# A change to a kernel

A Trainium2 kernel in Tile. Each change is traced through the code before it is run; then its result is given, and at the end why.

## The reference

~~~python
import numpy as np
def setup_inputs():
    batch, seq_len, d_model = (16, 2048, 256)
    return {'w': np.random.randn(d_model).astype(np.float32) * 0.1, 'u': np.random.randn(d_model).astype(np.float32), 'k': np.random.randn(batch, seq_len, d_model).astype(np.float32), 'v': np.random.randn(batch, seq_len, d_model).astype(np.float32)}
def reference(w: np.ndarray, u: np.ndarray, k: np.ndarray, v: np.ndarray) -> np.ndarray:
    batch, seq_len, d_model = k.shape
    output = np.zeros_like(v)
    for b in range(batch):
        aa = np.zeros(d_model, dtype=np.float32)
        bb = np.zeros(d_model, dtype=np.float32)
        pp = np.full(d_model, -1e+38, dtype=np.float32)
        for t in range(seq_len):
            kk = k[b, t, :].copy()
            vv = v[b, t, :].copy()
            ww = u + kk
            qq = np.maximum(pp, ww)
            e1 = np.exp(pp - qq)
            e2 = np.exp(ww - qq)
            output[b, t, :] = (e1 * aa + e2 * vv) / (e1 * bb + e2 + 1e-08)
            ww = pp - w + kk
            qq = np.maximum(ww, kk)
            e1 = np.exp(ww - qq)
            e2 = np.exp(kk - qq)
            aa = e1 * aa + e2 * vv
            bb = e1 * bb + e2
            pp = qq
    return output.astype(np.float32)
import numpy as _np_drawn
_drawn = setup_inputs
def setup_inputs():
    _np_drawn.random.seed(64133007)
    return _drawn()
~~~

## The kernel

This version passes the check below.

~~~python
from contextlib import ExitStack
import concourse.bass as bass
import concourse.tile as tile
from concourse import bass_utils, mybir
from concourse._compat import with_exitstack
F32 = mybir.dt.float32
F32R = mybir.dt.float32r
BF16 = mybir.dt.bfloat16
ALU = mybir.AluOpType
ACT = mybir.ActivationFunctionType
@with_exitstack
def kernel_body(
    ctx: ExitStack,
    tc: tile.TileContext,
    w: bass.AP,
    u: bass.AP,
    k: bass.AP,
    v: bass.AP,
    out: bass.AP,
):
    nc = tc.nc
    K = tc.keep_in_program_order
    PE, DVE, SC, POOL, SP = nc.tensor, nc.vector, nc.scalar, nc.gpsimd, nc.sync
    B, T, Dm = k.shape
    HS = 64
    TC = 2 * HS
    NST = T // TC
    D = 2 * Dm
    NP = 4 * NST
    RING = 12
    LAG = 10
    BYSP = 4
    EARLY = 10
    NK, NV, NVB, NRD, NOT = 8, 8, 2, 2, 3
    RS = 2.0 ** -20
    CAP = 54.0
    BIG = 1e30
    SLOT = 3.9
    LINK = 0.06
    consts = ctx.enter_context(tc.tile_pool(name="consts", bufs=1))
    kpool = ctx.enter_context(tc.tile_pool(name="kpool", bufs=NK))
    vpool = ctx.enter_context(tc.tile_pool(name="vpool", bufs=NV))
    vbpool = ctx.enter_context(tc.tile_pool(name="vbpool", bufs=NVB))
    rpool = ctx.enter_context(tc.tile_pool(name="rpool", bufs=NRD))
    opool = ctx.enter_context(tc.tile_pool(name="opool", bufs=NOT))
    small = ctx.enter_context(tc.tile_pool(name="small", bufs=2))
    psx = ctx.enter_context(tc.tile_pool(name="psx", bufs=1, space=bass.MemoryType.PSUM))
    psn = ctx.enter_context(tc.tile_pool(name="psn", bufs=1, space=bass.MemoryType.PSUM))
    pst = ctx.enter_context(tc.tile_pool(name="pst", bufs=1, space=bass.MemoryType.PSUM))
    pss = ctx.enter_context(tc.tile_pool(name="pss", bufs=1, space=bass.MemoryType.PSUM))
    GE, NE = ALU.is_ge, ALU.not_equal
    def select(ap, cmp, fill, base, cm, pattern):
        K(POOL.affine_select(out=ap, in_=ap, pattern=pattern, compare_op=cmp,
                             fill=fill, base=base, channel_multiplier=cm))
    def matrix(name, dt):
        return consts.tile([128, 128], dt, tag=name, name=name)
    def fill(ap, value):
        K(DVE.memset(ap.bitcast(F32) if ap.dtype == F32R else ap, value))
    def rows_of(x, n):
        c, p = divmod(n, 4)
        return x[4 * p:4 * p + 4, c * TC:(c + 1) * TC, :].rearrange("n t d -> t n d")
    KR, VR, VB = {}, {}, {}
    def load_k(n):
        if n < BYSP:
            KR[n] = vpool.tile([128, 4, Dm], F32, tag="vr", name="kf")
            K(SP.dma_start(out=KR[n], in_=rows_of(k, n)))
        else:
            KR[n] = kpool.tile([128, 4, Dm], F32R, tag="kr", name="kr")
            K(POOL.dma_start(out=KR[n], in_=rows_of(k, n)))
    def load_v(n):
        vr = vpool.tile([128, 4, Dm], F32, tag="vr", name="vr")
        K((SP if n < BYSP else POOL).dma_start(out=vr, in_=rows_of(v, n)))
        VR[n] = vr
    WU = consts.tile([128, 2, Dm], F32R, tag="WU", name="WU")
    def rows_wu(x, g0):
        K(POOL.dma_start(out=WU[g0::32, :, :], in_=bass.AP(
            tensor=x.tensor, offset=x.offset, ap=[[0, (128 - g0 + 31) // 32], [0, 2], list(x.ap[0])])))
    load_k(0)
    rows_wu(w, 0)
    rows_wu(u, 65)
    K(SC.preload_act_table_set("natural_log_exp_and_others"))
    Z = consts.tile([128, D], BF16, tag="Z", name="Z")
    K(DVE.memset(Z, 0.0))
    M1, I1 = matrix("M1", F32), matrix("I1", F32)
    K(DVE.memset(M1, -1.0))
    K(DVE.memset(I1, 0.0))
    idle = pss.tile([128, D], F32, tag="st", name="idle")
    for j in range(10):
        K(PE.matmul(idle, Z[:, 0:128], Z, start=True, stop=True, skip_group_check=True))
    select(M1, GE, 0.0, -1, -1, [[1, 128]])
    select(I1, NE, 1.0, 0, -1, [[1, 128]])
    COf = matrix("COf", F32)
    for h in range(2):
        K(POOL.iota(COf[HS * h:HS * h + HS, :], pattern=[[0, 2], [1, HS]], base=-HS // 2 - h, channel_multiplier=0,
                    allow_small_or_imprecise_dtypes=True))
    for g in (2, 3):
        select(COf, NE, 1.0, -32 * g - 1, 1, [[0, 128]])
    NLE, NLZ, CO = matrix("NLE", F32R), matrix("NLZ", F32R), matrix("CO", F32R)
    K(DVE.tensor_scalar(NLE, M1, 0.5, None, ALU.add))
    for h in range(2):
        fill(NLE[HS * h:HS * h + HS, HS * (1 - h):HS * (2 - h)], 0.0)
    K(DVE.tensor_tensor(NLZ, NLE, I1, ALU.add))
    K(DVE.tensor_copy(CO, COf))
    OH = consts.tile([128, 56], BF16, tag="OH", name="OH")
    fill(OH, 0.0)
    for h in range(2):
        fill(OH[HS * h:HS * h + HS, 22 + h:23 + h], 1.0)
        fill(OH[HS * h:HS * h + 1, 30 + h:31 + h], 1.0)
    Sel = consts.tile([128, 3, 2, 2, 4, 2], F32, tag="Sel", name="Sel")
    fill(Sel, 0.0)
    Lx = matrix("Lx", F32)
    K(POOL.tensor_scalar(Lx, M1, -1.0, None, ALU.mult))
    for h in range(2):
        select(Lx, NE, 1.0, -(HS * h + HS - 1), 1, [[0, 128]])
    SelM = Sel.rearrange("p a h x c i -> p (a h x c i)")
    def make_selector():
        for j, r in ((0, 64), (1, 0), (2, 8)):
            for h in range(2):
                select(Sel[:, j, h], NE, 1.0, -r - h, 1, [[-16, 2], [-2, 4], [-32, 2]])
    mats = {name: matrix(name, BF16) for name in ("Id", "IdN", "L", "LN")}
    def make_matrices():
        for h in range(2):
            fill(Lx[HS * h:HS * h + HS, HS * (1 - h):HS * (2 - h)], 0.0)
        for name, x, s in (("Id", I1, 1.0), ("IdN", I1, RS), ("L", Lx, 1.0), ("LN", Lx, RS)):
            K(DVE.tensor_single_scalar(mats[name], x, s, op=ALU.mult))
    EZR = consts.tile([128, 4, RING, 2, D], BF16, tag="EZR", name="EZR")
    def ez(n):
        return EZR[:, :, n % RING]
    X = psx.tile([128, 2, 2, D], F32, tag="X", name="X")
    def round_k(n):
        kr = kpool.tile([128, 4, Dm], F32R, tag="kr", name="kr")
        K(DVE.tensor_copy(kr, KR[n]))
        KR[n] = kr
    def logs(n, q, a):
        km = KR[n].rearrange("p (i n) d -> p i (n d)", i=2)
        for i in range(2):
            g = 32 * (2 * q + i)
            K(PE.matmul(X[:, a, i, :], CO[g:g + 1 + q, :], WU[g:g + 1 + q].rearrange("p n d -> p (n d)"),
                        start=True, stop=False, tile_position=(g, 0), skip_group_check=True))
        for i in range(2):
            K(PE.matmul(X[:, a, i, :], (NLE, NLZ)[q], km[:, i, :], start=False, stop=True, skip_group_check=True))
    def exps(n, q, a):
        K(SC.activation(ez(n)[:, q], X[:, a], ACT.Exp))
    def cast_v(n):
        vb = vbpool.tile([128, 4, Dm], BF16, tag="vb", name="vb")
        K((DVE if n < EARLY else POOL).tensor_copy(vb, VR.pop(n)))
        VB[n] = vb
    def times_v(n):
        vb = VB.pop(n).rearrange("p (i n) d -> p i (n d)", i=2)
        K(DVE.tensor_mul(ez(n)[:, 2:4], ez(n)[:, 0:2], vb.unsqueeze(1).broadcast_to([128, 2, 2, D])))
    AS, D1, L1, A0, FR, BC, A2 = range(7)
    U_of = [consts.tile([128, 7, 32, 3], F32, tag=f"U{j}", name=f"U{j}") for j in range(2)]
    G_of = [consts.tile([128, 3, 32, 3], F32, tag=f"G{j}", name=f"G{j}") for j in range(2)]
    TB_of = [consts.tile([128, 2, 32, 3], F32, tag=f"TB{j}", name=f"TB{j}") for j in range(2)]
    CB_of = [consts.tile([128, 4, 128], BF16, tag=f"CB{j}", name=f"CB{j}") for j in range(2)]
    AB = consts.tile([128, 2, 32, 3], F32, tag="AB", name="AB")
    st = {}
    def state_start():
        for j in range(2):
            K(POOL.memset(CB_of[j], 0.0))
            K(POOL.memset(U_of[j][:, FR, :, 0:1], -BIG))
            K(POOL.memset(G_of[j][:, :, :, 0:1], 0.0))
        K(POOL.memset(U_of[0][:, D1, :, 0:1], -100.0))
        K(POOL.memset(U_of[0][:, L1, :, 0:1], 0.0))
        K(POOL.memset(TB_of[0][:, :, :, 0:1], 0.0))
    def sums(n):
        c, p = divmod(n, 4)
        if p == 0:
            st[c, "tot"] = pst.tile([128, 256], F32, tag="tot", name="tot")
        t = st[c, "tot"]
        for x in range(2):
            s = 22 - 16 * x - 2 * p
            for j in range(4):
                q, i = divmod(j, 2)
                K(PE.matmul(t[32 * j:32 * j + 32, :], OH[:, s:s + 32], ez(n)[:, 2 * q, i, 256 * x:256 * x + 256],
                            start=p == 0 and x == 0, stop=p == 3 and x == 1,
                            tile_position=(0, 32 * j), skip_group_check=True))
    def copy_sums(c):
        ts = small.tile([128, 256], F32, tag="ts", name="ts")
        K(DVE.tensor_copy(ts, st.pop((c, "tot"))))
        st[c, "ts"] = ts
    def turn(c):
        TS = pss.tile([128, 6, 2, 2, 8], F32, tag="st", name="TS")
        ts = st.pop((c, "ts"))
        for b in range(2):
            K(PE.matmul(TS[:, :, :, b, :], ts[:, 128 * b:128 * b + 128], SelM, start=True, stop=True,
                        skip_group_check=True))
        st[c, "TSp"] = TS
    def copy_turn(c):
        TS = small.tile([128, 6, 32], F32, tag="TS", name="TS")
        K(DVE.tensor_copy(TS, st.pop((c, "TSp")).rearrange("p a x b m -> p a (x b m)")))
        st[c, "TS"] = TS
    def state_logs(c):
        K(SC.activation(U_of[c % 2][:, D1:D1 + 2, :, 1:3],
                        st[c, "TS"][:, 2:6, :].rearrange("p (a h) x -> p a x h", a=2), ACT.Ln))
    def state_frames(c):
        U = U_of[c % 2]
        K(DVE.tensor_tensor(U[:, FR, :, 1:3], U[:, L1, :, 0:2], U[:, L1, :, 1:3], ALU.add))
        flat = [U[:, j].rearrange("p x h -> p (x h)") for j in (AS, FR, D1)]
        K(DVE.tensor_tensor_scan(flat[0], flat[1], flat[2], 0.0, ALU.add, ALU.max))
    def state_offsets(c):
        U = U_of[c % 2]
        K(DVE.tensor_tensor(U[:, BC, :, 1:3], U[:, AS, :, 0:2], U[:, FR, :, 1:3], ALU.add))
        K(DVE.tensor_tensor(U[:, A0, :, 1:3], U[:, AS, :, 1:3], U[:, BC, :, 1:3], ALU.subtract))
        K(DVE.tensor_scalar(U[:, A2, :, 1:3], U[:, BC, :, 1:3], -1.0, -CAP, ALU.mult, ALU.max))
    def state_next(c):
        K(DVE.tensor_copy(U_of[(c + 1) % 2][:, D1:D1 + 2, :, 0], U_of[c % 2][:, AS:L1 + 1:2, :, 2]))
    def state_weights(c):
        K(SC.activation(G_of[c % 2][:, :, :, 1:3], U_of[c % 2][:, 0:7:3, :, 1:3], ACT.Exp, scale=-1.0))
    def state_chain(c):
        G, TB, TS = G_of[c % 2], TB_of[c % 2], st.pop((c, "TS"))
        K(DVE.tensor_mul(TB[:, :, :, 1:3], TS[:, 0:4, :].rearrange("p (a h) x -> p a x h", a=2),
                         G[:, 0, :, 1:3].unsqueeze(1).broadcast_to([128, 2, 32, 2])))
        for a in range(2):
            K(DVE.tensor_tensor_scan(AB[:, a].rearrange("p x h -> p (x h)"), G[:, 1].rearrange("p x h -> p (x h)"),
                                     TB[:, a].rearrange("p x h -> p (x h)"), 0.0, ALU.mult, ALU.add))
    def state_spread(c):
        CB, G = CB_of[c % 2], G_of[c % 2]
        K(DVE.tensor_mul(bass.AP(tensor=CB.tensor, offset=CB.offset, ap=[list(CB.ap[0]), [64, 2], [32, 2], [129, 4], [4, 8]]),
                         AB[:, :, :, 0:2].rearrange("p a (b m) h -> p a h b m", b=4),
                         G[:, 2, :, 1:3].rearrange("p (b m) h -> p h b m", b=4).unsqueeze(1).broadcast_to([128, 2, 2, 4, 8])))
    def state_keep(c):
        K(DVE.tensor_copy(TB_of[(c + 1) % 2][:, :, :, 0], AB[:, :, :, 2]))
    def turn_back(c):
        CT = pss.tile([128, 128], F32, tag="st", name="CT")
        for b in range(4):
            K(PE.matmul(CT, CB_of[c % 2][:, b, :], mats["Id"], start=b == 0, stop=b == 3, skip_group_check=True))
        st[c, "CT"] = CT
    def copy_back(c):
        cb = small.tile([128, 128], BF16, tag="cb", name="cb")
        K(DVE.tensor_copy(cb, st.pop((c, "CT"))))
        st[c, "cb"] = cb
    def inject(c):
        cb = st.pop((c, "cb"))
        r0 = 4 * c % RING
        for q in (1, 0):
            for h in range(2):
                r, x = HS * h + HS - 1, 32 * (2 * q + h)
                K(SP.dma_start(
                    out=EZR[r:r + 1, 2 * (1 - q), r0:r0 + 4, :, :].rearrange("o p i (b x) -> o (p i b) x", b=4),
                    in_=cb[x:x + 32, :]))
    RD, NUM, OT = {}, {}, {}
    def apply(out_tile, n, names, q0):
        for s in range(2):
            for i in range(2):
                for h in range(2):
                    r, o = HS * h, HS * ((h + i) % 2)
                    K(PE.matmul(out_tile[o:o + HS, i, :], mats[names[s]][r:r + HS, r:r + HS],
                                ez(n)[r:r + HS, q0 + s, i, :], start=s == 0, stop=s == 1,
                                tile_position=(r, o), skip_group_check=True))
    def den(n, a):
        apply(X[:, a], n, ("L", "Id"), 0)
    def log_den(n, a):
        rd = rpool.tile([128, 2, D], F32, tag="rd", name="rd")
        K(SC.activation(rd, X[:, a], ACT.Ln, scale=RS))
        RD[n] = rd
    def inverse(n):
        K(SC.activation(RD[n], RD[n], ACT.Exp, scale=-1.0))
    def num(n):
        NUM[n] = psn.tile([128, 2, D], F32, tag="num", name="num")
        apply(NUM[n], n, ("LN", "IdN"), 2)
    def mult(n):
        o = opool.tile([128, 4, Dm], F32, tag="ot", name="ot")
        K(DVE.tensor_mul(o.rearrange("p (i n) d -> p i (n d)", i=2), NUM.pop(n), RD.pop(n)))
        OT[n] = o
    def store(n):
        c, p = divmod(n, 4)
        o = OT.pop(n)
        K(SP.dma_start(out=out[4 * p:4 * p + 2, c * TC:(c + 1) * TC, :].rearrange("n t d -> t n d"), in_=o[:, 0:2, :]))
        for h in range(2):
            t0 = c * TC + HS * (1 - h)
            K(SP.dma_start(out=out[4 * p + 2:4 * p + 4, t0:t0 + HS, :].rearrange("n t d -> t n d"),
                           in_=o[HS * h:HS * h + HS, 2:4, :]))
    ops = {}
    def step(name, eng, cost, fn, args=(), after=(), behind=(), due=0.0, port=False, take=None, give=(), move=None):
        ops[name] = dict(eng=eng, cost=cost, fn=fn, args=args, after=after, behind=behind, due=due, port=port,
                         take=take, give=give, move=move)
    for n in range(NP):
        c = n // 4
        t = SLOT * n
        e = LAG * SLOT
        last = SLOT * (4 * c + 3)
        early = n < BYSP
        q = "SP" if early else "POOL"
        qc = 0.6 if early else 0.85
        if n:
            step(("LK", n), q, qc, load_k, (n,), behind=[("LK", n - 1)], due=t - 14 * SLOT, take=("V", -1 - n) if early else ("K", n), move=0.524)
            step(("LV", n), q, qc, load_v, (n,), behind=[("LV", n - 1)], due=t - 9 * SLOT, take=("V", n), move=0.524)
        else:
            step(("LK", n), "-", 0.0, None, take=("V", -1 - n), move=0.524)
            step(("LV", n), q, qc, load_v, (n,), take=("V", n), move=0.524)
        if early:
            step(("RK", n), "DVE", 0.7, round_k, (n,), [("LK", n)], due=t - 2 * SLOT, port=True, take=("K", n),
                 give=[("V", -1 - n)])
        src = ("RK", n) if early else ("LK", n)
        for j in range(2):
            step(("L", j, n), "PE", 0.8, logs, (n, j), [src], [("L", 1 - j, n - 1 + j)], t - 1.5 * SLOT, take=("X", (j, n)),
                 give=[("K", n)] if j else [])
            step(("X", j, n), "ACT", 0.94, exps, (n, j), [("L", j, n), ("NUM", n - RING), ("S", n - RING)],
                 [("X", 1 - j, n - 1 + j)], t, give=[("X", (j, n))])
        step(("CV", n), "DVE" if n < EARLY else "POOL", 0.7 if n < EARLY else 1.05, cast_v, (n,), [("LV", n)],
             [("CV", n - 1)], t, True, ("VB", n), [("V", n)])
        step(("TV", n), "DVE", 1.25, times_v, (n,), [("X", 1, n), ("CV", n)], [("TV", n - 1)], t + 2 * SLOT, True,
             None, [("VB", n)])
        step(("S", n), "PE", 0.32, sums, (n,), [("TV", n)] + ([("CS", c - 1)] if n % 4 == 0 else []), [("S", n - 1)],
             t + 3 * SLOT)
        if n % 4 == 3:
            chain = (("CS", "DVE", 0.40, copy_sums, ("S", n)), ("TU", "PE", 0.60, turn, ("CS", c), ("BK", c - 1)),
                     ("CT", "DVE", 0.33, copy_turn, ("TU", c)), ("SL", "ACT", 0.30, state_logs, ("CT", c)),
                     ("FR", "DVE", 0.55, state_frames, ("SL", c), ("SN", c - 1)),
                     ("OF", "DVE", 0.50, state_offsets, ("FR", c)), ("SW", "ACT", 0.35, state_weights, ("OF", c)),
                     ("CH", "DVE", 0.95, state_chain, ("SW", c), ("KP", c - 1)),
                     ("SS", "DVE", 0.43, state_spread, ("CH", c)), ("TK", "PE", 0.35, turn_back, ("SS", c)),
                     ("BK", "DVE", 0.29, copy_back, ("TK", c)))
            for name, eng, cost, fn, *after in chain:
                step((name, c), eng, cost, fn, (c,), after, due=last + 1)
            step(("IN", c), "SP", 2.4, inject, (c,), [("BK", c)], due=last - 9, move=0.0)
            if c + 1 < NST:
                step(("SN", c), "DVE", 0.20, state_next, (c,), [("OF", c)], due=last + 2 * SLOT)
                step(("KP", c), "DVE", 0.20, state_keep, (c,), [("CH", c)], due=last + 2 * SLOT)
        step(("DEN", n), "PE", 0.55, den, (n,), [("IN", c)], [("DEN", n - 1)], t + e, take=("X", ("d", n)))
        step(("LN", n), "ACT", 0.95, log_den, (n,), [("DEN", n)], [("INV", n - 1)], t + e, take=("RD", n),
             give=[("X", ("d", n))])
        step(("INV", n), "ACT", 0.95, inverse, (n,), [("LN", n)], due=t + e)
        step(("NUM", n), "PE", 0.55, num, (n,), [("IN", c), ("TV", n)], [("NUM", n - 1)], t + e + 1, take=("N", n))
        step(("MUL", n), "DVE", 1.26, mult, (n,), [("NUM", n), ("INV", n)], [("MUL", n - 1)], t + e + 2, take=("OT", n),
             give=[("N", n), ("RD", n)])
        step(("ST", n), "SP", 1.6, store, (n,), [("MUL", n)], due=t + e + 4, move=0.524)
        step(("SD", n), "-", 0.0, None, after=[("ST", n)], give=[("OT", n)])
    step("sel", "POOL", 3.6, make_selector, due=0)
    step("start", "POOL", 1.6, state_start, due=1)
    step("mats", "DVE", 1.3, make_matrices, due=6 * SLOT)
    for name in ops:
        if name[0] == "TU":
            ops[name]["after"].append("sel")
        elif name[0] in ("SL", "FR"):
            ops[name]["after"].append("start")
        elif name[0] in ("DEN", "NUM", "TK"):
            ops[name]["after"].append("mats")
    free = {"K": NK, "V": NV, "X": 2, "N": 1, "RD": NRD, "OT": NOT, "VB": NVB}
    free = {x: [(0.0, j) for j in range(m)] for x, m in free.items()}
    at = {"POOL": 3.5, "SP": 1.3, "ACT": 5.0, "DVE": 4.5, "PE": 5.6, "-": 0.0}
    need, users = {}, {}
    for name, o in ops.items():
        o["after"] = [(x, 1) for x in o["after"] if x in ops] + [(x, 0) for x in o["behind"] if x in ops]
        need[name] = len(o["after"])
        for x, kind in o["after"]:
            users.setdefault(x, []).append((name, kind))
    ready = {name: 0.0 for name in ops if not need[name]}
    held, port, hbm, out_end = {}, 0.0, 0.0, 0.0
    while ready:
        best = {}
        for name, t in ready.items():
            o = ops[name]
            t = max(t, at[o["eng"]], port if o["port"] else 0.0)
            if o["take"]:
                if not free[o["take"][0]]:
                    continue
                t = max(t, min(free[o["take"][0]])[0])
            best.setdefault(o["eng"], []).append((t, o["due"], name))
        pick = []
        for eng, some in best.items():
            t0 = min(some, key=lambda x: x[0])[0]
            pick.append(min((x for x in some if x[0] <= t0 + 0.2), key=lambda x: x[1]))
        t, _, name = min(pick, key=lambda x: x[:2])
        o = ops[name]
        del ready[name]
        end = t + o["cost"]
        if o["eng"] != "-":
            at[o["eng"]] = end
        if o["port"]:
            port = end
        args = list(o["args"])
        if o["take"]:
            buf = min(free[o["take"][0]])
            free[o["take"][0]].remove(buf)
            held[o["take"]] = buf[1]
            if o["take"][0] == "X":
                args.append(buf[1])
        elif o["give"] and o["give"][0][0] == "X":
            args.append(held[o["give"][0]])
        if name[0] == "LN":
            args.append(held["X", ("d", name[1])])
        done = end + LINK
        if o["move"] is not None:
            rate = 0.35 if end < 36 else 0.40
            if name[0] == "ST":
                out_end = max(out_end, end + 0.3) + o["move"] / rate * (2 if hbm > end else 1)
                hbm += o["move"] / rate
                done = out_end + 1.6
            else:
                hbm = max(hbm, end + 0.3) + o["move"] / rate
                done = max(end + 1.9, hbm + 1.6 if o["move"] else 0.0)
        for x in o["give"]:
            free[x[0]].append((done, held.pop(x)))
        if o["fn"]:
            o["fn"](*args)
        for x, kind in users.get(name, ()):
            need[x] -= 1
            ops[x]["when"] = max(ops[x].get("when", 0.0), done if kind else end)
            if not need[x]:
                ready[x] = ops[x]["when"]
    assert not any(need.values())
_INS = ['w', 'u', 'k', 'v']
_OUTS = [((16, 2048, 256), 'float32')]
def kernel(**inputs):
    import numpy as _np
    import concourse.bacc as _bacc
    import concourse.tile as _tile
    from concourse import mybir as _mybir
    from concourse.bass_utils import run_bass_kernel_spmd as _run
    nc = _bacc.Bacc("TRN2", target_bir_lowering=False, num_devices=1)
    arrays, args = {}, []
    for name in _INS:
        a = _np.ascontiguousarray(inputs[name])
        if a.dtype.kind in "iu":
            a = a.astype(_np.int64)
        arrays[f"in_{name}_dram"] = a
        args.append(nc.dram_tensor(f"in_{name}_dram", a.shape, _mybir.dt.from_np(a.dtype), kind="ExternalInput").ap())
    for i, (shape, dtype) in enumerate(_OUTS):
        dt = _mybir.dt.from_np(_np.dtype(dtype))
        args.append(nc.dram_tensor(f"out_{i}_dram", shape, dt, kind="ExternalOutput").ap())
    with _tile.TileContext(nc) as tc:
        kernel_body(tc, *args)
    r = _run(nc, [arrays], core_ids=[0])
    got = tuple(r.results[0][f"out_{i}_dram"] for i in range(len(_OUTS)))
    return got[0]
~~~

## The check

Each version is built for the chip and then run in the instruction-level simulator with its race detector on. The run must end, and the outputs must be finite and agree with the reference within bounds. A version can fail by a data race, a semaphore race, a deadlock, NaN or inf, wrong values, a read of memory that it has not written, or a refusal by the build. The simulator fills memory that was never written with NaN and refuses most reads of bytes that still belong to an earlier tile. Tile gives a tile its slot at its first write; tiles of one tag take their slots in the order in which the code first writes them, while other ready work may be reordered; a deadlock over slots is found when the kernel is built.

## Change 1, to the kernel above

~~~diff
--- before.py
+++ after.py
@@ -37,6 +37,7 @@
     BIG = 1e30
     SLOT = 3.9
     LINK = 0.06
+    SPARE = 0.25
     consts = ctx.enter_context(tc.tile_pool(name="consts", bufs=1))
     kpool = ctx.enter_context(tc.tile_pool(name="kpool", bufs=NK))
     vpool = ctx.enter_context(tc.tile_pool(name="vpool", bufs=NV))
@@ -84,9 +85,11 @@
     M1, I1 = matrix("M1", F32), matrix("I1", F32)
     K(DVE.memset(M1, -1.0))
     K(DVE.memset(I1, 0.0))
-    idle = pss.tile([128, D], F32, tag="st", name="idle")
-    for j in range(10):
-        K(PE.matmul(idle, Z[:, 0:128], Z, start=True, stop=True, skip_group_check=True))
+    TOT = pst.tile([128, 2, 256], F32, tag="tot", name="TOT")
+    def zeros(m):
+        for j in range(m):
+            K(PE.matmul(TOT[:, 1, :], Z[:, 0:128], Z[:, 0:256], start=True, stop=True, skip_group_check=True))
+    zeros(20)
     select(M1, GE, 0.0, -1, -1, [[1, 128]])
     select(I1, NE, 1.0, 0, -1, [[1, 128]])
     COf = matrix("COf", F32)
@@ -165,9 +168,7 @@
         K(POOL.memset(TB_of[0][:, :, :, 0:1], 0.0))
     def sums(n):
         c, p = divmod(n, 4)
-        if p == 0:
-            st[c, "tot"] = pst.tile([128, 256], F32, tag="tot", name="tot")
-        t = st[c, "tot"]
+        t = TOT[:, 0, :]
         for x in range(2):
             s = 22 - 16 * x - 2 * p
             for j in range(4):
@@ -177,7 +178,7 @@
                             tile_position=(0, 32 * j), skip_group_check=True))
     def copy_sums(c):
         ts = small.tile([128, 256], F32, tag="ts", name="ts")
-        K(DVE.tensor_copy(ts, st.pop((c, "tot"))))
+        K(DVE.tensor_copy(ts, TOT[:, 0, :]))
         st[c, "ts"] = ts
     def turn(c):
         TS = pss.tile([128, 6, 2, 2, 8], F32, tag="st", name="TS")
@@ -347,6 +348,7 @@
         for x, kind in o["after"]:
             users.setdefault(x, []).append((name, kind))
     ready = {name: 0.0 for name in ops if not need[name]}
+    pe = at["PE"]
     held, port, hbm, out_end = {}, 0.0, 0.0, 0.0
     while ready:
         best = {}
@@ -370,6 +372,9 @@
             at[o["eng"]] = end
         if o["port"]:
             port = end
+        if o["eng"] == "PE":
+            zeros(int((t - pe - SPARE) / 0.11) if t > pe + SPARE else 0)
+            pe = end
         args = list(o["args"])
         if o["take"]:
             buf = min(free[o["take"][0]])
~~~

### Trace

1. The hunks, in order.
 - `SPARE = 0.25`: a Python constant only.
 - `idle` (pool `pss`, tag `st`) and its 10 matmuls go. `TOT` (pool `pst`, tag `tot`, [128, 2, 256] F32) arrives, with `zeros(m)` writing `TOT[:, 1, :]`, called first with m = 20.
 - `sums`: the tile per c goes; the target is `TOT[:, 0, :]` for every c.
 - `copy_sums`: reads `TOT[:, 0, :]` instead of the popped tile.
 - `pe = at["PE"]`: starts at 5.6.
 - In the list scheduler, before each PE op's `fn` runs, `zeros(int((t - pe - SPARE) / 0.11) ...)` is issued, then `pe = end`.

2. Space. `TOT` takes 2 × 256 × 4 = 2048 bytes per partition, exactly one bank. `X` takes 2·2·512·4 = 8192 bytes (4 banks), `num` 2 banks, `st` 1, `tot` 1: 8 banks of 8. The old `tot` of 1024 bytes was already padded to one bank, so nothing grows. `idle` was one user of the single `st` slot; without it `TS` of c = 0 is the first user. No deadlock follows from that.

3. Operands of `zeros`. `Z[:, 0:128]` is stationary, `Z[:, 0:256]` moving, both BF16 in SBUF; the output is 128 partitions × 256 fp32 columns inside one bank. That is legal for TensorE. `K(DVE.memset(Z, 0.0))` stands before the first call, so Z is written. Nothing reads `TOT[:, 1, :]`. The names `zeros`, `TOT` and `pe` are defined before use; `t` in the loop is the start time, set just above.

4. Does sharing one tile between PE writes and the DVE copy make a bank conflict? `copy_sums` reads half 0 on DVE while a `zeros` may be writing half 1 in the same bank. Both belong to one tile, and Tile orders any same-bank pair of two engines within a tensor. So the copy waits for earlier filler, and later filler waits for the copy. There is also `("CS", c - 1)` in the `after` list of S at n % 4 == 0, which puts the copy before the next group in the emitted order. This closes as a cost in time, not a race.

5. Does `zeros` disturb half 0? Its data no: it addresses columns 256 to 511 only. Its written-bits are another matter. `zeros` has `start=True`. The Trainium skill's PSUM page states that a first matmul clears the bits over the whole 2 KiB bank that holds the output, on each 32-partition quadrant written, whichever bytes it writes. M = 128 gives all four quadrants. So each `zeros` matmul clears the bits of `TOT[:, 0, :]` on all 128 partitions and leaves the data in place.

6. Is that harmful to `sums`? The group runs over four calls: `start=p == 0 and x == 0, stop=p == 3 and x == 1`. Calls p = 1, 2, 3 have `start=False` and rely on set bits in order to add. If filler falls between p = 0 and p = 1, the first matmul of p = 1 in each quadrant (x = 0) finds clear bits and overwrites all 32 rows × 256 columns. Its x = 1 matmul then adds.

7. What is overwritten? `OH` has ones in columns 22 + h and 30 + h, and the slice starts at s = 22 − 16x − 2p. So call (p, x) puts values into local rows 16x + 2p + h and 16x + 2p + 8 + h, and zeros into the other rows. With p = 0 the rows are 0, 1, 8, 9, 16, 17, 24, 25; with p = 1 they are 2, 3, 10, 11, 18, 19, 26, 27. An overwrite by p = 1 therefore leaves exact 0.0 in the p = 0 rows; the x = 1 matmul adds 0.0 there. Filler after `stop` of p = 3 would be harmless, because the data stays.

8. Does filler really fall inside a group? It needs a PE gap of at least 0.25 + 0.11 = 0.36 us. The scheduler's first trips: SP starts at 1.3 and issues LK1, LK2, LK3, LV0 (start 3.1), LV1 (3.7), because LV1 stands behind LV0 and the K loads have earlier due times. Each move occupies 0.524 / 0.35 = 1.5 us of `hbm`. That goes to 1.8, 3.7, 5.2, 6.7 for K0 to K3, 8.2 for V0, 9.7 for K4 (POOL at 3.5) and 11.2 for V1. Done adds 1.6: V0 at about 9.8, K4 at 11.3, V1 at 12.8.

9. From there CV0 runs at about 9.8 to 10.5 and TV0 to about 11.8, with S0 near 12. CV1 runs at 12.8 to 13.5 and TV1 to about 14.8, so S1 comes near 14.9. Between them PE has at most the two `logs` of tile 4 (0.8 each), as K5 lands near 15.8 and DEN needs IN of c = 0. Some 1 us or more is idle before S1, so `zeros` gets several matmuls directly ahead of `sums(1)`. The exact times may shift by some tenths.

10. A middle trip of that stage: before DEN starts, PE work per tile is 0.8 + 0.8 + 0.32 = 1.92 us against 3.0 us of loading per tile. Gaps of about 1 us therefore recur between S2 and S3 too, each wiping the earlier p rows. In the steady state PE work is about 1.92 + 0.55 + 0.55 + 0.24 = 3.26 us per slot of about 3.9 us; gaps there may be smaller, but group c = 0 is hit already. PE writes land in issue order and `K` keeps program order, so no schedule escapes it.

11. Downstream of c = 0. `copy_sums` carries the zeros into `ts`. `turn` selects rows r = 0 and r = 8 plus h + 16x + 2·(p) + 32i through `Sel`; for the lost p the products sum to 0.0. `state_logs` takes `ACT.Ln` of `TS[:, 2:6, :]`, which is Ln(0): −inf. The ScalarE page of the Trainium skill gives special results for ±0 per function without listing Ln's, so −inf is the mathematical value assumed.

12. Next, `U[FR] = L1[0:2] + L1[1:3]` is −inf at h = 1; the scan gives AS = max(AS0 − inf, −inf) = −inf; BC = AS0 + FR = −inf; A0 = AS − BC = −inf + inf = NaN. `state_weights` exponentiates A0 into `G[:, 1]`, the scan in `state_chain` carries NaN into `AB`, `state_spread` into `CB`. `turn_back` contracts NaN with `Id` over the partitions, which spreads it, and `inject` puts it into `EZR` for `den` and `num`. If Ln(0) were a finite large negative instead, the same sums would still be wrong and the result would be wrong values.

13. Does anything restore the lost rows? No later instruction of the group writes p = 0 again, and `start` of the next group comes after the copy. Nothing closes the fault.

14. Ranking. The cleared bits in the shared bank are certain in the first group, since the emitted program holds filler between S0 and S1. The bank sharing with DVE is ordered by Tile, and space and operands are legal. The first visible sign is expected to be −inf from Ln of a zero sum, then NaN in the state and the outputs; finite wrong values are the smaller alternative.

Verdict before the run: it produces NaN or inf (chance of passing: 4 in 100).

### Result

The version produced NaN or inf.

~~~text
NonfiniteError: dt.float32@TS_397_set+64:[[192, 128], [64, 2], [1, 32], [32, 2]]_acted has 12288 nonfinite elements, 75%
~~~

## Trying a fix

Steps 5, 6 and 11 found it. `TS_397_set+64` is `TS[:, 2:6, :]`, read by `state_logs`; its Ln output has 128·2·32·2 = 16384 elements. Nonfinite are 12288, three quarters, which fits p = 0, 1 and 2 being wiped and only p = 3 surviving.

~~~diff
--- before.py
+++ after.py
@@ -87,8 +87,8 @@
     K(DVE.memset(I1, 0.0))
     TOT = pst.tile([128, 2, 256], F32, tag="tot", name="TOT")
-    def zeros(m):
+    def zeros(m, first=False):
         for j in range(m):
-            K(PE.matmul(TOT[:, 1, :], Z[:, 0:128], Z[:, 0:256], start=True, stop=True, skip_group_check=True))
-    zeros(20)
+            K(PE.matmul(TOT[:, 1, :], Z[:, 0:128], Z[:, 0:256], start=first, stop=True, skip_group_check=True))
+    zeros(20, True)
     select(M1, GE, 0.0, -1, -1, [[1, 128]])
     select(I1, NE, 1.0, 0, -1, [[1, 128]])
~~~

Later filler no longer clears bits, so half 0 accumulates across p = 0 to 3. In half 1 it adds 0.0 to the zeros written by the first 20, or overwrites after a `sums` start cleared the bank. Those 20 precede every group. Space and instruction counts stay the same. The remaining risk is an ordering fault around `copy_sums` that the early stop hid; Tile's same-bank ordering speaks against it. Chance of passing: 92 in 100.

The patched version passed the check.

The run confirms that the group needed its written-bits kept; the patched version was not run on a chip. The patch cures the fault: the filler still runs in the gaps, but `start=first` is true in the first 20 alone. It gives up no part of the change. Another place to mend is the list scheduler, which could skip `zeros` while a group is open, at the loss of that filler.

## Why change 1 failed

The deciding rule is the one on the Trainium skill's PSUM page: a first matmul clears the written-bits, not the data, of the whole bank on the quadrants it writes, even where the columns are disjoint.

Before the change, `tot` had a bank to itself, so no other `start=True` fell inside a group; the `idle` matmuls went to the `st` bank.

A chip would be harmed: the page gives the clearing as measured on trn2, with wrong sums and no error. What Ln gives for zero on a chip was not run.

The trace in hindsight. Steps 5 to 7 decided it; step 10's gap "between S2 and S3 too" is the one that explains why all of p = 0, 1 and 2 are lost.

Step 9 is false in "S0 near 12" and "Some 1 us or more is idle before S1". By the scheduler's 0.2 window with earlier due times, the second logs of tile 3 and both logs of tile 4 go first. S0 starts at about 14.84, and S1 follows at about 15.16 with no gap. So step 9's filler "directly ahead of `sums(1)`" does not exist, and step 14's reason, "the emitted program holds filler between S0 and S1", is false as well. The first wiping gap is before `logs` of tile 6: PE is free at about 17.70 and K6 is done at about 18.77, so int(0.82 / 0.11) = 7 fillers.

Step 8's load times recount correctly. The result shows for step 11 that Ln of zero is nonfinite in the simulator; the message does not say that it is −inf. Step 12's later NaN was not reached.

To carry over. When filler matmuls with `start=True` are put into a PSUM bank, check whether an accumulation group in the same bank and quadrants stays open across the points where the filler can be issued, even if the columns are disjoint.
